# A change to a kernel

A Trainium2 kernel in Tile for eight cores. Each change is traced through the code before it is run; then its result is given, and at the end why.

## The inputs

From the reference program:

~~~python
D_MODEL = 1024
BATCH = 1
SEQ = 1024
DEPTH = 1
MIX_WIDTH = D_MODEL
CONV_WIDTH = MIX_WIDTH // 2
CONV_GROUPS = 8
CONV_GROUP_DIM = CONV_WIDTH // CONV_GROUPS
CONV_K = 3
SB_WIDTH = MIX_WIDTH - CONV_WIDTH
SB_HEADS = 8
SB_HEAD_DIM = SB_WIDTH // SB_HEADS
Q_BLOCK = 128
PROJ_WIDTH = 3 * CONV_WIDTH + 3 * SB_WIDTH
N_GROUPS = 4
EXPERTS_PER_GROUP = 8
N_EXPERTS = N_GROUPS * EXPERTS_PER_GROUP
TOP_K = 2
D_EXPERT = D_MODEL // 2
DISPATCH_BLOCK = 256
EPS = 1e-6
kernel_name = "hymba_conv_stickbreak_hiermoe"
_drawn_inputs = setup_float32
def setup_float32(seed: int = 0) -> dict:
    key = jax.random.key(0)
    ks = jax.random.split(key, 20)
    f32 = jnp.float32
    nrm = lambda k, shape, s: jax.random.normal(k, shape, f32) * s
    gain = lambda k, shape: 1.0 + 0.02 * jax.random.normal(k, shape, f32)
    return {
        "x": jax.random.normal(ks[0], (BATCH, SEQ, D_MODEL), f32),
        "norm_mix_w": gain(ks[1], (DEPTH, D_MODEL)),
        "w_in": nrm(ks[2], (DEPTH, D_MODEL, PROJ_WIDTH), D_MODEL ** -0.5),
        "conv_w": nrm(ks[3], (DEPTH, CONV_K, CONV_WIDTH), CONV_K ** -0.5),
        "q_norm_w": gain(ks[4], (DEPTH, SB_HEAD_DIM)),
        "k_norm_w": gain(ks[5], (DEPTH, SB_HEAD_DIM)),
        "group_norm_conv_w": gain(ks[6], (DEPTH, CONV_GROUPS, CONV_GROUP_DIM)),
        "group_norm_attn_w": gain(ks[7], (DEPTH, SB_HEADS, SB_HEAD_DIM)),
        "w_out": nrm(ks[8], (DEPTH, MIX_WIDTH, D_MODEL), MIX_WIDTH ** -0.5),
        "norm_ffn_w": gain(ks[9], (DEPTH, D_MODEL)),
        "w_group": nrm(ks[10], (DEPTH, D_MODEL, N_GROUPS), D_MODEL ** -0.5),
        "b_group": nrm(ks[11], (DEPTH, N_GROUPS), 0.01),
        "w_expert": nrm(ks[12], (DEPTH, D_MODEL, N_EXPERTS), D_MODEL ** -0.5),
        "b_expert": nrm(ks[13], (DEPTH, N_EXPERTS), 0.01),
        "w1": nrm(ks[14], (DEPTH, N_EXPERTS, D_MODEL, D_EXPERT), D_MODEL ** -0.5),
        "w3": nrm(ks[15], (DEPTH, N_EXPERTS, D_MODEL, D_EXPERT), D_MODEL ** -0.5),
        "w2": nrm(ks[16], (DEPTH, N_EXPERTS, D_EXPERT, D_MODEL), D_EXPERT ** -0.5),
    }
def setup_float32(seed=0):
    import zlib
    import numpy as np
    out = dict(_drawn_inputs(seed))
    spreads = {}
    factors = {'q_norm_w': 4.857,
     'k_norm_w': 4.541,
     'group_norm_conv_w': 3.256,
     'group_norm_attn_w': 3.355,
     'norm_ffn_w': 3.024,
     'b_group': 6.345,
     'b_expert': 5.432}
    for name, (base, spread) in spreads.items():
        noise = np.random.default_rng([zlib.crc32(name.encode()), seed]).standard_normal(out[name].shape)
        drawn = base * np.exp(spread * noise) if base else spread * noise
        out[name] = __import__('jax').numpy.asarray(drawn.astype(out[name].dtype))
    for name, factor in factors.items():
        out[name] = (out[name] * factor).astype(out[name].dtype)
    return out
def setup_inputs():
    return {k: jnp.asarray(v).astype(jnp.bfloat16) for k, v in setup_float32(0).items()}
~~~

## The kernel

This version passes the check below.

~~~python
import concourse.bass as bass
import concourse.tile as tile
from concourse import mybir
BF = mybir.dt.bfloat16
F32 = mybir.dt.float32
I32 = mybir.dt.int32
F16 = mybir.dt.float16
ALU = mybir.AluOpType
ACTF = mybir.ActivationFunctionType
AX = mybir.AxisListType
GROUPS = [list(range(8))]
EPS = 1e-6
C8 = ("core_a", "core_b", "hbm")
JT = 3
JC = JT * 128
def input_shard_spec():
    return {
        "conv_w": (None, None, C8),
        "group_norm_conv_w": (None, C8, None),
        "group_norm_attn_w": (None, C8, None),
        "w1": (None, C8, None, None),
        "w3": (None, C8, None, None),
        "w2": (None, ("core_a", "core_b"), None, "hbm"),
    }
def kernel(tc, ins, outs):
    nc = tc.nc
    out = outs[0]
    x = ins["x"][0]
    w_in = ins["w_in"][0]
    w_out = ins["w_out"][0]
    pid = nc.sync.partition_id()
    xh_dram = nc.dram_tensor("xh_all", [1024, 1024], BF)
    cpool_cm = tc.sbuf_pool(name="const", bufs=1)
    cp = cpool_cm.__enter__()
    wpool_cm = tc.sbuf_pool(name="weights", bufs=1)
    wp = wpool_cm.__enter__()
    front_cm = tc.sbuf_pool(name="front", bufs=1)
    fp = front_cm.__enter__()
    work_cm = tc.sbuf_pool(name="work", bufs=2)
    wk = work_cm.__enter__()
    win = fp.tile([128, 8, 384], BF, name="win")
    seg = [1536, 2048, 0, 512, 1024, 2560]
    w2t = wp.tile([128, 8, 4, 512], BF, name="w2t")
    w2f = w2t[:].rearrange("p e m f -> p (e m f)")
    xt = [w2f[:, i * 1024:(i + 1) * 1024] for i in range(8)]
    rows = cp.tile([24, 128], BF, name="rows")
    brow = cp.tile([1, 512], BF, name="brow")
    nc.sync.dma_start(out=xt[0], in_=x[0:128, :])
    for s, b in enumerate(seg):
        nc.sync.dma_start(
            out=win[:, :, s * 64:(s + 1) * 64],
            in_=w_in[:, bass.ds(pid * 64 + b, 64)].rearrange("(k p) c -> p k c", p=128),
        )
    nc.scalar.dma_start(out=rows[0:8, :], in_=ins["norm_mix_w"][0].rearrange("(k p) -> k p", p=128))
    nc.scalar.dma_start(out=rows[8:16, :], in_=ins["norm_ffn_w"][0].rearrange("(k p) -> k p", p=128))
    nc.scalar.dma_start(out=rows[16:17, 0:64], in_=ins["group_norm_conv_w"][0])
    nc.scalar.dma_start(out=rows[16:17, 64:128], in_=ins["group_norm_attn_w"][0])
    nc.scalar.dma_start(out=brow[0:1, 0:64], in_=ins["conv_w"][0, 1:2, :])
    nc.scalar.dma_start(out=brow[0:1, 64:128], in_=ins["conv_w"][0, 0:1, :])
    nc.scalar.dma_start(out=brow[0:1, 128:192], in_=ins["conv_w"][0, 2:3, :])
    nc.scalar.dma_start(out=brow[0:1, 192:256], in_=ins["q_norm_w"][:, :])
    nc.scalar.dma_start(out=brow[0:1, 256:320], in_=ins["k_norm_w"][:, :])
    nc.scalar.dma_start(out=brow[0:1, 320:324], in_=ins["b_group"][:, :])
    nc.scalar.dma_start(out=brow[0:1, 324:356], in_=ins["b_expert"][:, :])
    for i in range(1, 8):
        nc.sync.dma_start(out=xt[i], in_=x[i * 128:(i + 1) * 128, :])
    wout = wp.tile([128, 8, 1024], BF, name="wout")
    nc.sync.dma_start(out=wout[0:64], in_=w_out[0:512, :].rearrange("(c p) d -> p c d", p=64))
    nc.sync.dma_start(out=wout[64:128], in_=w_out[512:1024, :].rearrange("(c p) d -> p c d", p=64))
    wr = cp.tile([128, 8, 36], BF, name="wr")
    nc.scalar.dma_start(out=wr[:, :, 0:4], in_=ins["w_group"][0].rearrange("(k p) c -> p k c", p=128))
    nc.scalar.dma_start(out=wr[:, :, 4:36], in_=ins["w_expert"][0].rearrange("(k p) c -> p k c", p=128))
    xown = cp.tile([128, 1024], BF, name="xown")
    nc.sync.dma_start(out=xown[:], in_=x[bass.ds(pid * 128, 128), :])
    w1s, w3s, w2s = [], [], []
    w13 = wp.tile([128, 8, 8, 512], BF, name="w13")
    for e in range(4):
        a = w13[:, 2 * e]
        b = w13[:, 2 * e + 1]
        w1s.append(a)
        w3s.append(b)
        nc.sync.dma_start(out=a, in_=ins["w1"][0, e].rearrange("(k p) h -> p k h", p=128))
        nc.sync.dma_start(out=b, in_=ins["w3"][0, e].rearrange("(k p) h -> p k h", p=128))
    for e in range(4, 8):
        nc.sync.dma_start(out=w2t[:, e], in_=ins["w2"][0, e].rearrange("(k p) h -> p k h", p=128))
    pidv = nc.vector.partition_id()
    zb = cp.tile([128, 128], BF, name="zb")
    nc.gpsimd.memset(zb[:], 0.0)
    ob = cp.tile([128, 128], BF, name="ob")
    nc.gpsimd.memset(ob[:], 1.0)
    zf = cp.tile([128, 128], F32, name="zf")
    nc.gpsimd.memset(zf[:], 0.0)
    def diag(name, base, src, dt):
        t = cp.tile([128, 128], dt, name=name)
        nc.gpsimd.affine_select(out=t[:], in_=src[:], pattern=[[1, 128]], compare_op=ALU.not_equal,
                                fill=1.0, base=base, channel_multiplier=-1)
        return t
    identb = diag("identb", 0, zb, BF)
    identf = diag("identf", 0, zf, F32)
    S1 = diag("S1", -1, zb, BF)
    S2 = diag("S2", -2, zb, BF)
    E1 = diag("E1", 127, zb, BF)
    E2 = diag("E2", 126, zb, BF)
    maskb = cp.tile([128, 128], BF, name="maskb")
    nc.gpsimd.affine_select(out=maskb[:], in_=zb[:], pattern=[[-1, 128]], compare_op=ALU.is_gt,
                            fill=-30000.0, base=0, channel_multiplier=1)
    tri = cp.tile([128, 128], BF, name="tri")
    nc.gpsimd.affine_select(out=tri[:], in_=ob[:], pattern=[[1, 128]], compare_op=ALU.is_gt,
                            fill=0.0, base=0, channel_multiplier=-1)
    iota16 = cp.tile([128, JC], F16, name="iota16")
    nc.gpsimd.iota(iota16[:], pattern=[[1, JC]], base=0, channel_multiplier=0, allow_small_or_imprecise_dtypes=True)
    pidx = cp.tile([128, 1], F32, name="pidx")
    nc.gpsimd.iota(pidx[:], pattern=[[1, 1]], base=0, channel_multiplier=1, allow_small_or_imprecise_dtypes=True)
    tbase = cp.tile([128, 8], F32, name="tbase")
    nc.gpsimd.iota(tbase[:], pattern=[[128, 8]], base=0, channel_multiplier=0, allow_small_or_imprecise_dtypes=True)
    mhalf = cp.tile([128, 8], F32, name="mhalf")
    nc.gpsimd.memset(mhalf[:], -0.5)
    def rsq(dst, src):
        n = src.shape[-1]
        nc.gpsimd.tensor_tensor(out=dst, in0=src, in1=mhalf[:, 0:n], op=ALU.pow)
    ps_cm = tc.psum_pool(name="psA", bufs=1)
    pp = ps_cm.__enter__()
    vecs = cp.tile([128, 24], F32, name="vecs")
    pv = pp.tile([128, 512], F32, name="small", bufs=2)
    nc.tensor.matmul(pv[:, 0:17], rows[0:17, :], identb[0:17, 0:17], start=True, stop=True)
    nc.vector.tensor_copy(out=vecs[:, 0:17], in_=pv[:, 0:17])
    bc = cp.tile([128, 512], F32, name="bc")
    pb = pp.tile([128, 512], F32, name="small", bufs=2)
    nc.tensor.matmul(pb[:, 0:356], ob[0:1, :], brow[0:1, 0:356], start=True, stop=True)
    nc.vector.tensor_copy(out=bc[:, 0:356], in_=pb[:, 0:356])
    gqk = cp.tile([128, 64], F32, name="gqk")
    nc.vector.tensor_mul(out=gqk[:], in0=bc[:, 192:256], in1=bc[:, 256:320])
    w3c = bc[:, 0:192].rearrange("p (i c) -> p i c", i=3)
    gn = vecs[:, 16:17]
    Wh = fp.tile([128, 8, 384], BF, name="Wh")
    Wl = fp.tile([128, 8, 384], BF, name="Wl")
    for k in range(8):
        nc.scalar.activation(out=Wh[:, k], in_=win[:, k], func=ACTF.Copy, scale=vecs[:, k:k + 1])
        nc.vector.scalar_tensor_tensor(out=Wl[:, k], in0=win[:, k], scalar=vecs[:, k:k + 1], in1=Wh[:, k],
                                       op0=ALU.mult, op1=ALU.subtract)
    wrg = cp.tile([128, 8, 36], F32, name="wrg")
    for k in range(8):
        nc.gpsimd.tensor_scalar(out=wrg[:, k], in0=wr[:, k], scalar1=vecs[:, 8 + k:9 + k], scalar2=None, op0=ALU.mult)
    QKT = fp.tile([128, 8, 3, 128], BF, name="QKT")
    ytx = cp.tile([128, 8, 256], BF, name="ytx")
    yrx = cp.tile([128, 8, 256], BF, name="yrx")
    msx = fp.tile([128, 8], F32, name="msx")
    rstd = fp.tile([128, 8], F32, name="rstd")
    Ths, Tls, dvs, prs_, yns, scs = [], [], [], [], [], []
    def stats(lo, hi):
        for i in range(lo, hi):
            jx = wk.tile([128, 1024], BF, name="jx", bufs=1)
            nc.scalar.activation(out=jx[:], in_=xt[i], func=ACTF.Square, scale=1.0 / 32, accum_out=msx[:, i:i + 1])
        nc.gpsimd.tensor_scalar(out=msx[:, lo:hi], in0=msx[:, lo:hi], scalar1=EPS, scalar2=None, op0=ALU.add)
        rsq(rstd[:, lo:hi], msx[:, lo:hi])
    def project(i):
        pT = pp.tile([128, 8, 128], BF, name="pT")
        for k in range(8):
            nc.tensor.transpose(pT[:, k], xt[i][:, k * 128:(k + 1) * 128], identb[:])
        xT = wk.tile([128, 8, 128], BF, name="xT")
        nc.vector.tensor_copy(out=xT[:], in_=pT[:])
        pj = pp.tile([128, 384], F32, name="pj")
        for k in range(8):
            nc.tensor.matmul(pj[:], xT[:, k], Wh[:, k], start=(k == 0), stop=False)
        for k in range(8):
            nc.tensor.matmul(pj[:], xT[:, k], Wl[:, k], start=False, stop=(k == 7))
        pr = wk.tile([128, 576], F32, name="pr", bufs=3)
        nc.scalar.activation(out=pr[:, 0:384], in_=pj[:], func=ACTF.Copy, scale=rstd[:, i:i + 1])
        prs_.append(pr)
    def prepare(i):
        pr = prs_[i]
        st = wk.tile([128, 2], F32, name="st")
        sq = wk.tile([128, 2, 64], F32, name="sq")
        for a in range(2):
            nc.vector.tensor_tensor_reduce(out=sq[:, a], in0=pr[:, a * 64:a * 64 + 64], in1=pr[:, a * 64:a * 64 + 64],
                                           scale=1.0 / 64, scalar=EPS, op0=ALU.mult, op1=ALU.add, accum_out=st[:, a:a + 1])
        rqk = wk.tile([128, 2], F32, name="rqk")
        rsq(rqk[:], st[:])
        qk = wk.tile([128, 3, 128], BF, name="qk")
        nc.vector.tensor_scalar(out=qk[:, 0, 0:64], in0=pr[:, 0:64], scalar1=rqk[:, 0:1], scalar2=None, op0=ALU.mult)
        kn = wk.tile([128, 64], F32, name="kn")
        nc.vector.scalar_tensor_tensor(out=kn[:], in0=pr[:, 64:128], scalar=rqk[:, 1:2], in1=gqk[:],
                                       op0=ALU.mult, op1=ALU.mult)
        nc.vector.scalar_tensor_tensor(out=qk[:, 0, 64:128], in0=pr[:, 0:64], scalar=rqk[:, 0:1], in1=qk[:, 0, 0:64],
                                       op0=ALU.mult, op1=ALU.subtract)
        knb = kn[:].unsqueeze(1).broadcast_to([128, 2, 64])
        nc.vector.tensor_copy(out=qk[:, 1].rearrange("p (a d) -> p a d", a=2), in_=knb)
        nc.vector.tensor_sub(out=qk[:, 2].rearrange("p (a d) -> p a d", a=2), in0=knb,
                             in1=qk[:, 1].rearrange("p (a d) -> p a d", a=2))
        pq = pp.tile([128, 3, 128], BF, name="small", bufs=2)
        for a in range(3):
            nc.tensor.transpose(pq[:, a], qk[:, a], identb[:])
        nc.scalar.copy(out=QKT[:, i], in_=pq[:])
        u = wk.tile([128, 64], F32, name="u")
        nc.gpsimd.tensor_mul(out=u[:], in0=pr[:, 192:256], in1=pr[:, 256:320])
        nc.gpsimd.tensor_mul(out=pr[:, 384:576].rearrange("p (i c) -> p i c", i=3), in0=w3c,
                             in1=u[:].unsqueeze(1).broadcast_to([128, 3, 64]))
        Th = fp.tile([128, 192], BF, name=f"Th{i % 4}")
        Tl = fp.tile([128, 192], BF, name=f"Tl{i % 4}")
        nc.gpsimd.tensor_copy(out=Th[:], in_=pr[:, 320:512])
        nc.vector.tensor_sub(out=Tl[:], in0=pr[:, 320:512], in1=Th[:])
        sh = pp.tile([128, 128], F32, name="small", bufs=2)
        nc.tensor.matmul(sh[:], S1[:], Th[:, 0:128], start=True, stop=False)
        if i > 0:
            nc.tensor.matmul(sh[:], E1[:], Ths[-1][:, 0:128], start=False, stop=False)
            nc.tensor.matmul(sh[:], E1[:], Tls[-1][:, 0:128], start=False, stop=False)
            nc.tensor.matmul(sh[:, 64:128], E2[:], Ths[-1][:, 128:192], start=False, stop=False, skip_group_check=True)
            nc.tensor.matmul(sh[:, 64:128], E2[:], Tls[-1][:, 128:192], start=False, stop=False, skip_group_check=True)
        nc.tensor.matmul(sh[:, 64:128], S2[:], Th[:, 128:192], start=False, stop=False, skip_group_check=True)
        nc.tensor.matmul(sh[:, 64:128], S2[:], Tl[:, 128:192], start=False, stop=False, skip_group_check=True)
        nc.tensor.matmul(sh[:], S1[:], Tl[:, 0:128], start=False, stop=True)
        Ths.append(Th)
        Tls.append(Tl)
        dvf = wk.tile([128, 64], F32, name="dvf")
        nc.vector.tensor_sub(out=dvf[:], in0=sh[:, 0:64], in1=pr[:, 320:384])
        dv = fp.tile([128, 2, 64], BF, name=f"dv{i}")
        nc.gpsimd.tensor_copy(out=dv[:, 0], in_=dvf[:])
        nc.gpsimd.tensor_sub(out=dv[:, 1], in0=dvf[:], in1=dv[:, 0])
        dvs.append(dv)
        yn = wk.tile([128, 128], F32, name="yn", bufs=3)
        sc = wk.tile([128, 2], F32, name="sc", bufs=3)
        nc.vector.tensor_add(out=yn[:, 0:64], in0=sh[:, 64:128], in1=pr[:, 512:576])
        nc.gpsimd.tensor_mul(out=yn[:, 0:64], in0=yn[:, 0:64], in1=pr[:, 128:192])
        sq3 = wk.tile([128, 64], F32, name="sq3")
        nc.vector.tensor_tensor_reduce(out=sq3[:], in0=yn[:, 0:64], in1=yn[:, 0:64], scale=1.0 / 64, scalar=EPS,
                                       op0=ALU.mult, op1=ALU.add, accum_out=sc[:, 0:1])
        yns.append(yn)
        scs.append(sc)
    def attend(i):
        n = (i + 1) * 128
        chunks = [(512, n), (0, 512)] if n > 512 else [(0, n)]
        Pt = wk.tile([128, 1024], F32, name="Pt")
        hi = wk.tile([128, 1024], BF, name="hi")
        lo = wk.tile([128, 1024], BF, name="lo")
        op = pp.tile([128, 192], F32, name="op")
        o = op[:, 0:64]
        nb = i + 1
        done = 0
        for ci, (lo_k, hi_k) in enumerate(chunks):
            m = hi_k - lo_k
            ka, kb_ = lo_k // 128, hi_k // 128
            z = pp.tile([128, 512], F32, name="z", bufs=2)
            qs = QKT[:, i, 0]
            zz = z[:, 0:m].rearrange("p (t s) -> p t s", s=128)
            nc.tensor.matmul(zz, qs, QKT[:, ka:kb_, 1], start=True, stop=False)
            if hi_k == n:
                nc.tensor.matmul(z[:, m - 128:m], identb[:], maskb[:], start=False, stop=False, skip_group_check=True)
            nc.tensor.matmul(zz, qs, QKT[:, ka:kb_, 2], start=False, stop=True)
            kap = wk.tile([128, 512], F32, name="kap")
            nc.scalar.activation(out=kap[:, 0:m], in_=z[:, 0:m], func=ACTF.Sigmoid, scale=-0.125)
            init = 1.0 if ci == 0 else Pt[:, hi_k:hi_k + 1]
            nc.vector.tensor_tensor_scan(out=Pt[:, lo_k:hi_k][:, ::-1], data0=kap[:, 0:m][:, ::-1],
                                         data1=kap[:, 0:m][:, ::-1], initial=init, op0=ALU.mult, op1=ALU.bypass)
            pt = pp.tile([128, 512], F32, name="pt")
            for kb in range(m // 128):
                nc.tensor.transpose(pt[:, kb * 128:(kb + 1) * 128], Pt[:, lo_k + kb * 128:lo_k + (kb + 1) * 128], identf[:])
            nc.scalar.activation(out=hi[:, lo_k:hi_k], in_=pt[:, 0:m], func=ACTF.Copy, bias=-1.0)
            nc.vector.scalar_tensor_tensor(out=lo[:, lo_k:hi_k], in0=pt[:, 0:m], scalar=1.0, in1=hi[:, lo_k:hi_k],
                                           op0=ALU.subtract, op1=ALU.subtract)
            for kb in range(ka, kb_):
                hs_ = hi[:, kb * 128:(kb + 1) * 128]
                nc.tensor.matmul(o, hs_, dvs[kb][:, 0], start=(done == 0), stop=False)
                nc.tensor.matmul(o, hs_, dvs[kb][:, 1], start=False, stop=False)
                nc.tensor.matmul(o, lo[:, kb * 128:(kb + 1) * 128], dvs[kb][:, 0], start=False, stop=(done == nb - 1))
                done += 1
        yn, sc = yns[i], scs[i]
        jo = wk.tile([128, 64], F32, name="jo")
        nc.scalar.copy(out=yn[:, 64:128], in_=o)
        nc.vector.tensor_tensor_reduce(out=jo[:], in0=yn[:, 64:128], in1=yn[:, 64:128], scale=1.0 / 64, scalar=EPS,
                                       op0=ALU.mult, op1=ALU.add, accum_out=sc[:, 1:2])
        rc = wk.tile([128, 2], F32, name="rc")
        rsq(rc[:], sc[:])
        ynn = wk.tile([128, 128], F32, name="ynn")
        nc.vector.tensor_tensor(out=ynn[:].rearrange("p (a d) -> p a d", a=2), in0=yn[:].rearrange("p (a d) -> p a d", a=2),
                                in1=rc[:].unsqueeze(2).broadcast_to([128, 2, 64]), op=ALU.mult)
        py = op[:, 64:192]
        nc.tensor.transpose(py, ynn[:], identf[:])
        nc.scalar.activation(out=ytx[:, i, 0:128], in_=py, func=ACTF.Copy, scale=gn)
        nc.vector.scalar_tensor_tensor(out=ytx[:, i, 128:256], in0=py, scalar=gn, in1=ytx[:, i, 0:128],
                                       op0=ALU.mult, op1=ALU.subtract)
    stats(0, 1)
    project(0)
    prepare(0)
    stats(1, 2)
    project(1)
    prepare(1)
    stats(2, 4)
    for i in range(8):
        if i == 1:
            stats(4, 8)
        if i + 2 < 8:
            project(i + 2)
            prepare(i + 2)
        attend(i)
    ps_cm.__exit__(None, None, None)
    with tc.collective(replica_groups=GROUPS, shared_outs=[yrx[:]], sems=1) as cc:
        inc = cc.remote_dma_broadcast_einops(yrx[:], ytx[:], remote_sem=cc.sems[0], rearrange="R p S f -> S p R f")
        cc.wait_inc(cc.sems[0], inc, acquire=[yrx[:]])
    for e in (2, 3, 1, 0):
        nc.sync.dma_start(out=w2t[:, e], in_=ins["w2"][0, e].rearrange("(k p) h -> p k h", p=128))
    work_cm.__exit__(None, None, None)
    front_cm.__exit__(None, None, None)
    mid_cm = tc.sbuf_pool(name="mid", bufs=1)
    mp = mid_cm.__enter__()
    psb_cm = tc.psum_pool(name="psB", bufs=1)
    pq = psb_cm.__enter__()
    xp = pq.tile([128, 1024], F32, name="xp")
    for h in range(2):
        for r in range(8):
            for l in range(2):
                nc.tensor.matmul(xp[:, h * 512:(h + 1) * 512], yrx[:, r, l * 128:(l + 1) * 128],
                                 wout[:, r, h * 512:(h + 1) * 512], start=(r == 0 and l == 0), stop=(r == 7 and l == 1))
    X1A = mp.tile([128, 2112], F32, name="X1A")
    x1 = X1A[:, 0:1024]
    x1T = X1A[:, 1024:2048].rearrange("p (k t) -> p k t", k=8)
    ss2 = mp.tile([128, 2], F32, name="ss2")
    jk = mp.tile([128, 1024], BF, name="jk")
    pl = pq.tile([128, 36], F32, name="pl")
    for h in range(2):
        sl = slice(h * 512, (h + 1) * 512)
        nc.vector.tensor_add(out=x1[:, sl], in0=xp[:, sl], in1=xown[:, sl])
        nc.scalar.activation(out=jk[:, sl], in_=x1[:, sl], func=ACTF.Square, scale=1.0 / 32, accum_out=ss2[:, h:h + 1])
        pT2 = pq.tile([128, 4, 128], F32, name=f"pT2_{h}")
        for k in range(4):
            nc.tensor.transpose(pT2[:, k], x1[:, (4 * h + k) * 128:(4 * h + k + 1) * 128], identf[:])
        if h == 0:
            nc.vector.tensor_copy(out=x1T[:, 0:4], in_=pT2[:])
        else:
            nc.scalar.copy(out=x1T[:, 4:8], in_=pT2[:])
    for k in range(8):
        nc.tensor.matmul(pl[:], x1T[:, k], wrg[:, k], start=(k == 0), stop=(k == 7))
    ms2 = mp.tile([128, 1], F32, name="ms2")
    nc.vector.scalar_tensor_tensor(out=ms2[:], in0=ss2[:, 0:1], scalar=EPS, in1=ss2[:, 1:2], op0=ALU.add, op1=ALU.add)
    r2 = mp.tile([128, 1], F32, name="r2")
    rsq(r2[:], ms2[:])
    rms2 = mp.tile([128, 1], F32, name="rms2")
    nc.vector.reciprocal(out=rms2[:], in_=r2[:])
    xh = mp.tile([128, 1024], BF, name="xh")
    nc.vector.tensor_scalar(out=xh[:], in0=x1, scalar1=r2[:, 0:1], scalar2=None, op0=ALU.mult)
    with tc.collective(replica_groups=GROUPS, shared_outs=[xh_dram[:]], sems=1) as cc:
        inc = cc.remote_dma_broadcast_einops(xh_dram[:], xh[:], remote_sem=cc.sems[0], repeat="R p f -> S (R p) f")
        cc.wait_inc(cc.sems[0], inc, acquire=[xh_dram[:]])
    lg = mp.tile([128, 36], F32, name="lg")
    nc.vector.scalar_tensor_tensor(out=lg[:], in0=pl[:], scalar=r2[:, 0:1], in1=bc[:, 320:356], op0=ALU.mult, op1=ALU.add)
    gmx = mp.tile([128, 1], F32, name="gmx")
    nc.vector.tensor_reduce(out=gmx[:], in_=lg[:, 0:4], axis=AX.X, op=ALU.max)
    gs = mp.tile([128, 4], F32, name="gs")
    nc.vector.tensor_scalar(out=gs[:], in0=lg[:, 0:4], scalar1=gmx[:, 0:1], scalar2=None, op0=ALU.subtract)
    gmask = mp.tile([128, 4], F32, name="gmask")
    nc.vector.tensor_scalar(out=gmask[:], in0=gs[:], scalar1=0.0, scalar2=None, op0=ALU.is_ge)
    sg1 = mp.tile([128, 4], F32, name="sg1")
    nc.scalar.activation(out=sg1[:], in_=gs[:], func=ACTF.Sigmoid)
    sg2 = mp.tile([128, 4], F32, name="sg2")
    nc.scalar.activation(out=sg2[:], in_=gs[:], func=ACTF.Sigmoid, scale=-1.0)
    nc.vector.reciprocal(out=sg2[:], in_=sg2[:])
    gx = mp.tile([128, 4], F32, name="gx")
    gsum = mp.tile([128, 1], F32, name="gsum")
    nc.vector.tensor_tensor_reduce(out=gx[:], in0=sg1[:], in1=sg2[:], scale=1.0, scalar=0.0, op0=ALU.mult, op1=ALU.add,
                                   accum_out=gsum[:])
    pg = mp.tile([128, 1], F32, name="pg")
    nc.vector.reciprocal(out=pg[:], in_=gsum[:])
    gneg = mp.tile([128, 4], F32, name="gneg")
    nc.vector.tensor_scalar(out=gneg[:], in0=gmask[:], scalar1=1.0, scalar2=1e30, op0=ALU.subtract, op1=ALU.mult)
    elm = mp.tile([128, 4, 8], F32, name="elm")
    nc.vector.tensor_tensor(out=elm[:], in0=lg[:, 4:36].rearrange("p (g e) -> p g e", g=4),
                            in1=gneg[:].unsqueeze(2).broadcast_to([128, 4, 8]), op=ALU.add)
    mx8 = mp.tile([128, 8], F32, name="mx8")
    nc.vector.max(out=mx8[:], in_=elm[:].rearrange("p g e -> p (g e)"))
    vs = mp.tile([128, 1], F32, name="vs")
    nc.vector.scalar_tensor_tensor(out=vs[:], in0=mx8[:, 0:1], scalar=-1.0, in1=mx8[:, 1:2], op0=ALU.mult, op1=ALU.subtract)
    sel = mp.tile([128, 32], F32, name="sel")
    elf = elm[:].rearrange("p g e -> p (g e)")
    nc.vector.tensor_scalar(out=sel[:], in0=elf, scalar1=mx8[:, 1:2], scalar2=pg[:, 0:1], op0=ALU.is_ge, op1=ALU.mult)
    elc = mp.tile([128, 32], F32, name="elc")
    nc.vector.tensor_scalar(out=elc[:], in0=elf, scalar1=-1e4, scalar2=None, op0=ALU.max)
    ge = mp.tile([128, 32], F32, name="ge")
    nc.scalar.activation(out=ge[:], in_=elc[:], func=ACTF.Sigmoid, scale=2.0, bias=vs[:, 0:1])
    itx = mp.tile([128, 8, 8], F32, name="itx")
    irx = mp.tile([128, 8, 8], F32, name="irx")
    nc.vector.memset(itx[:], 0.0)
    nc.vector.tensor_tensor(out=itx[:, :, 0:4], in0=ge[:].rearrange("p (s e) -> p s e", s=8),
                            in1=sel[:].rearrange("p (s e) -> p s e", s=8), op=ALU.mult)
    nc.vector.tensor_copy(out=itx[:, :, 4:5].rearrange("p (g b) o -> p g (b o)", g=4),
                          in_=gmask[:].unsqueeze(2).broadcast_to([128, 4, 2]))
    nc.vector.tensor_copy(out=itx[:, :, 5:6].rearrange("p s o -> p (s o)"), in_=rms2[:, 0:1].broadcast_to([128, 8]))
    for s in range(1, 8, 2):
        nc.vector.memset(itx[:, s, 6:7], 1.0)
    with tc.collective(replica_groups=GROUPS, shared_outs=[irx[:]], sems=1) as cc:
        inc = cc.remote_dma_broadcast_einops(irx[:], itx[:], remote_sem=cc.sems[0], rearrange="R p S f -> S p R f")
        cc.wait_inc(cc.sems[0], inc, acquire=[irx[:]])
    info = mp.tile([128, 8, 8], F32, name="info")
    nc.vector.tensor_copy(out=info[:], in_=irx[:])
    mk = mp.tile([128, 8, 5], BF, name="mk")
    nc.vector.tensor_scalar(out=mk[:], in0=info[:, :, 0:5], scalar1=0.0, scalar2=None, op0=ALU.is_gt)
    ppos = pq.tile([128, 8, 5], F32, name="ppos")
    mkf = mk[:].rearrange("p t c -> p (t c)")
    nc.tensor.matmul(ppos[:].rearrange("p t c -> p (t c)"), zb[:], mkf, start=True, stop=False)
    for t in range(7):
        nc.tensor.matmul(ppos[:, t + 1:8, :], ob[:], mk[:, t:t + 1, :].broadcast_to([128, 7 - t, 5]),
                         start=False, stop=False, skip_group_check=True)
    nc.tensor.matmul(ppos[:].rearrange("p t c -> p (t c)"), tri[:], mkf, start=False, stop=True)
    pos = mp.tile([128, 8, 5], F32, name="pos")
    mneg = mp.tile([128, 8, 5], F32, name="mneg")
    nc.vector.tensor_scalar(out=mneg[:], in0=mk[:], scalar1=1.0, scalar2=-2000.0, op0=ALU.subtract, op1=ALU.mult)
    nc.vector.tensor_tensor(out=pos[:], in0=ppos[:], in1=mneg[:], op=ALU.add)
    tokc = mp.tile([128, 8, 2], BF, name="tokc")
    nc.gpsimd.tensor_copy(out=tokc[:, :, 0:1].rearrange("p t o -> p (t o)"), in_=tbase[:])
    nc.gpsimd.tensor_copy(out=tokc[:, :, 1:2].rearrange("p t o -> p (t o)"), in_=pidx[:, 0:1].broadcast_to([128, 8]))
    cols = mp.tile([128, 5, 8, 6], BF, name="cols")
    nc.gpsimd.tensor_copy(out=cols[:, :, :, 0:2], in_=tokc[:].unsqueeze(1).broadcast_to([128, 5, 8, 2]))
    for e in range(4):
        nc.vector.tensor_copy(out=cols[:, e, :, 2], in_=info[:, :, e])
        nc.vector.tensor_sub(out=cols[:, e, :, 3], in0=info[:, :, e], in1=cols[:, e, :, 2])
        nc.gpsimd.tensor_copy(out=cols[:, e, :, 4], in_=pos[:, :, 4])
        nc.gpsimd.tensor_sub(out=cols[:, e, :, 5], in0=pos[:, :, 4], in1=cols[:, e, :, 4])
    nc.gpsimd.memset(cols[:, 4, :, 2], 1.0)
    nc.gpsimd.tensor_copy(out=cols[:, 4, :, 4], in_=info[:, :, 5])
    nc.gpsimd.tensor_sub(out=cols[:, 4, :, 5], in0=info[:, :, 5], in1=cols[:, 4, :, 4])
    nc.gpsimd.memset(cols[:, 4, :, 3], 0.0)
    OHA = mp.tile([128, 4096 + 8 * JC], BF, name="OHA")
    OH = OHA[:, 0:4096].rearrange("p (e t s) -> p e t s", e=4, t=8)
    OHG = OHA[:, 4096:].rearrange("p (t s) -> p t s", t=8)
    for e in range(4):
        for t in range(8):
            nc.vector.tensor_scalar(out=OH[:, e, t], in0=iota16[:, 0:128], scalar1=pos[:, t, e:e + 1], scalar2=None, op0=ALU.is_equal)
    for t in range(8):
        nc.gpsimd.tensor_scalar(out=OHG[:, t], in0=iota16[:], scalar1=pos[:, t, 4:5], scalar2=None, op0=ALU.is_equal)
    meta = mp.tile([128, 4, 6], F32, name="meta")
    mi = mp.tile([128, 4], I32, name="mi")
    smeta = mp.tile([128, 4, 3], F32, name="smeta")
    Xg = [mp.tile([128, 1024], BF, name=f"Xg{e}") for e in range(4)]
    hx = [mp.tile([128, 516], BF, name=f"hx{e}") for e in range(4)]
    hr = [wout[:].rearrange("p c d -> p (c d)")[:, 0:4128].rearrange("p (r f) -> p r f", r=8),
          OHA[:, 0:4128].rearrange("p (r f) -> p r f", r=8)]
    hr.append(X1A[:, 0:2064].bitcast(BF).rearrange("p (r f) -> p r f", r=8))
    hr.append(mp.tile([128, 8, 516], BF, name="hr3")[:])
    hs = [mp.tile([128, 2, 516], BF, name=f"hs{e}") for e in range(4)]
    Wc = [mp.tile([128, JC], BF, name=f"Wc{e}") for e in range(8)]
    for e in range(4):
        pm = pq.tile([128, 6], F32, name="pm")
        for t in range(8):
            nc.tensor.matmul(pm[:], OH[:, e, t], cols[:, e, t], start=(t == 0), stop=(t == 7))
        nc.vector.tensor_copy(out=meta[:, e], in_=pm[:])
        nc.vector.tensor_tensor(out=smeta[:, e], in0=meta[:, e, 0:6:2], in1=meta[:, e, 1:6:2], op=ALU.add)
        nc.vector.tensor_copy(out=mi[:, e:e + 1], in_=smeta[:, e, 0:1])
        nc.gpsimd.indirect_dma_start(out=Xg[e][:], out_offset=None, in_=xh_dram[:],
                                     in_offset=bass.IndirectOffsetOnAxis(ap=mi[:, e:e + 1], axis=0),
                                     bounds_check=1023, oob_is_err=False)
        nc.vector.tensor_copy(out=hx[e][:, 512:516], in_=meta[:, e, 2:6])
    gm = mp.tile([128, JT, 6], F32, name="gm")
    gsm = mp.tile([128, JT, 3], F32, name="gsm")
    gi = mp.tile([128, JT], I32, name="gi")
    sidx = mp.tile([128, JT], I32, name="sidx")
    sidf = mp.tile([128, JT], F32, name="sidf")
    srx = mp.tile([128, 8, JT], I32, name="srx")
    gif = mp.tile([128, JT], F32, name="gif")
    xj = [mp.tile([128, 512], BF, name=f"xj{j}") for j in range(JT)]
    xh_half = xh_dram[:].rearrange("t (h f) -> (t h) f", h=2)
    for j in range(JT):
        pm = pq.tile([128, 6], F32, name="pm")
        for t in range(8):
            nc.tensor.matmul(pm[:], OHG[:, t, j * 128:(j + 1) * 128], cols[:, 4, t], start=(t == 0), stop=(t == 7))
        nc.vector.tensor_copy(out=gm[:, j], in_=pm[:])
        nc.vector.tensor_tensor(out=gsm[:, j], in0=gm[:, j, 0:6:2], in1=gm[:, j, 1:6:2], op=ALU.add)
        nc.vector.scalar_tensor_tensor(out=gif[:, j:j + 1], in0=gsm[:, j, 0:1], scalar=2.0, in1=info[:, 0, 6:7],
                                       op0=ALU.mult, op1=ALU.add)
        nc.vector.tensor_copy(out=gi[:, j:j + 1], in_=gif[:, j:j + 1])
        nc.vector.tensor_scalar(out=sidf[:, j:j + 1], in0=gsm[:, j, 1:2], scalar1=1.0, scalar2=-4096.0, op0=ALU.subtract, op1=ALU.mult)
        nc.vector.tensor_add(out=sidf[:, j:j + 1], in0=sidf[:, j:j + 1], in1=gsm[:, j, 0:1])
        nc.vector.tensor_copy(out=sidx[:, j:j + 1], in_=sidf[:, j:j + 1])
        nc.gpsimd.indirect_dma_start(out=xj[j][:], out_offset=None, in_=xh_half,
                                     in_offset=bass.IndirectOffsetOnAxis(ap=gi[:, j:j + 1], axis=0),
                                     bounds_check=2047, oob_is_err=False)
    with tc.collective(replica_groups=GROUPS, shared_outs=[srx[:]], sems=1) as cc:
        inc = cc.remote_dma_broadcast_einops(srx[:], sidx[:], remote_sem=cc.sems[0], repeat="R p f -> S p R f")
        cc.wait_inc(cc.sems[0], inc, acquire=[srx[:]])
    psb_cm.__exit__(None, None, None)
    ex_cm = tc.sbuf_pool(name="ex", bufs=2)
    ep = ex_cm.__enter__()
    psc_cm = tc.psum_pool(name="psC", bufs=1)
    pc = psc_cm.__enter__()
    gfb = vecs[:, 8:16].unsqueeze(2).broadcast_to([128, 8, 128])
    prx = w13[:, 0:3].rearrange("p j k h -> p j (k h)")
    prs = [prx[:, j].rearrange("p (r f) -> p r f", r=8) for j in range(JT)]
    w2b = [w2t[:, e] for e in range(8)]
    with tc.collective(replica_groups=GROUPS, shared_outs=hr, sems=4) as cc:
        for e in range(4):
            pg_ = pc.tile([128, 8, 128], BF, name="t")
            for k in range(8):
                nc.tensor.transpose(pg_[:, k], Xg[e][:, k * 128:(k + 1) * 128], identb[:])
            xgT = ep.tile([128, 8, 128], BF, name="xgT")
            nc.vector.tensor_tensor(out=xgT[:], in0=pg_[:], in1=gfb, op=ALU.mult)
            pa = pc.tile([128, 4, 128], F32, name="a")
            pb2 = pc.tile([128, 4, 128], F32, name="b")
            for w, ps in ((w1s[e], pa), (w3s[e], pb2)):
                for m in range(4):
                    for k in range(8):
                        nc.tensor.matmul(ps[:, m], w[:, k, m * 128:(m + 1) * 128], xgT[:, k], start=(k == 0), stop=(k == 7))
            sa = ep.tile([128, 4, 128], BF, name="sa")
            nc.scalar.activation(out=sa[:], in_=pa[:], func=ACTF.Silu)
            nc.vector.tensor_tensor(out=hx[e][:, 0:512].rearrange("p (m t) -> p m t", m=4), in0=sa[:], in1=pb2[:], op=ALU.mult)
            inc = cc.remote_dma_broadcast_einops(hr[e], hx[e][:], remote_sem=cc.sems[e], repeat="R p f -> S p R f")
            cc.wait_inc(cc.sems[e], inc, acquire=[hr[e]])
    pbuf = [mp.tile([128, 512], BF, name=f"pbuf{j}") for j in range(JT)]
    Ys = []
    pair0 = pidv // 2 * 2
    for e in range(4):
        nc.vector.tensor_copy(out=hs[e][:], in_=hr[e][:, bass.ds(pair0, 2), :])
        for s in range(2):
            sm = ep.tile([128, 2], F32, name="sm")
            nc.vector.tensor_tensor(out=sm[:], in0=hs[e][:, s, 512:516:2], in1=hs[e][:, s, 513:516:2], op=ALU.add)
            nc.vector.tensor_scalar(out=Wc[2 * e + s][:], in0=iota16[:], scalar1=sm[:, 1:2], scalar2=sm[:, 0:1],
                                    op0=ALU.is_equal, op1=ALU.mult)
            py = pc.tile([128, 512], F32, name="y", bufs=2)
            for m in range(4):
                nc.tensor.matmul(py[:], hs[e][:, s, m * 128:(m + 1) * 128], w2b[4 * s + e][:, m], start=(m == 0), stop=(m == 3))
            Y = Xg[e][:, s * 512:(s + 1) * 512]
            nc.scalar.copy(out=Y, in_=py[:])
            Ys.append(Y)
    out2 = out[0]
    prev = None
    with tc.collective(replica_groups=GROUPS, shared_outs=[t for t in prs], sems=JT) as cc:
        for j in range(JT):
            cmb = pc.tile([128, 512], F32, name="cmb", bufs=2)
            for q in range(8):
                nc.tensor.matmul(cmb[:], Wc[q][:, j * 128:(j + 1) * 128], Ys[q], start=(q == 0), stop=(q == 7))
            nc.vector.scalar_tensor_tensor(out=pbuf[j][:], in0=xj[j][:], scalar=gsm[:, j, 2:3], in1=cmb[:],
                                           op0=ALU.mult, op1=ALU.add)
            inc = cc.remote_dma_broadcast_einops(prs[j], pbuf[j][:], remote_sem=cc.sems[j], repeat="R p f -> S p R f")
            cc.wait_inc(cc.sems[j], inc, acquire=[prs[j]])
    ws = []
    for j in range(JT):
        for g in range(4):
            wi = nc.gpsimd.indirect_dma_start(out=out2, out_offset=bass.IndirectOffsetOnAxis(ap=srx[:, 2 * g, j:j + 1], axis=0),
                                              in_=prx[:, j, g * 1024:(g + 1) * 1024], in_offset=None, bounds_check=1023,
                                              oob_is_err=False)
            for p in ws:
                tc.declare_no_dep(wi.ins, p.ins, reason="the rows of two tiles are disjoint")
            ws.append(wi)
    for cm in (psc_cm, ex_cm, mid_cm, wpool_cm, cpool_cm):
        cm.__exit__(None, None, None)
~~~

## The check

Each version is built for the chip and then run in the instruction-level simulator with its race detector on. The run must end, and the outputs must be finite and agree with the reference within bounds. A version can fail by a data race, a semaphore race, a deadlock, NaN or inf, wrong values, a read of memory that it has not written, or a refusal by the build. The simulator fills memory that was never written with NaN and refuses most reads of bytes that still belong to an earlier tile. Tile gives a tile its slot at its first write; tiles of one tag take their slots in the order in which the code first writes them, while other ready work may be reordered; a deadlock over slots is found when the kernel is built.

## Change 1, to the kernel above

~~~diff
--- before.py
+++ after.py
@@ -121,11 +121,11 @@
     ps_cm = tc.psum_pool(name="psA", bufs=1)
     pp = ps_cm.__enter__()
     vecs = cp.tile([128, 24], F32, name="vecs")
-    pv = pp.tile([128, 512], F32, name="small", bufs=2)
+    pv = pp.tile([128, 512], F32, name="small", bufs=3)
     nc.tensor.matmul(pv[:, 0:17], rows[0:17, :], identb[0:17, 0:17], start=True, stop=True)
     nc.vector.tensor_copy(out=vecs[:, 0:17], in_=pv[:, 0:17])
     bc = cp.tile([128, 512], F32, name="bc")
-    pb = pp.tile([128, 512], F32, name="small", bufs=2)
+    pb = pp.tile([128, 512], F32, name="small", bufs=3)
     nc.tensor.matmul(pb[:, 0:356], ob[0:1, :], brow[0:1, 0:356], start=True, stop=True)
     nc.vector.tensor_copy(out=bc[:, 0:356], in_=pb[:, 0:356])
     gqk = cp.tile([128, 64], F32, name="gqk")
@@ -154,17 +154,17 @@
         nc.gpsimd.tensor_scalar(out=msx[:, lo:hi], in0=msx[:, lo:hi], scalar1=EPS, scalar2=None, op0=ALU.add)
         rsq(rstd[:, lo:hi], msx[:, lo:hi])
     def project(i):
-        pT = pp.tile([128, 8, 128], BF, name="pT")
+        pT = pp.tile([128, 8, 128], BF, name="big", bufs=3)
         for k in range(8):
             nc.tensor.transpose(pT[:, k], xt[i][:, k * 128:(k + 1) * 128], identb[:])
         xT = wk.tile([128, 8, 128], BF, name="xT")
         nc.vector.tensor_copy(out=xT[:], in_=pT[:])
-        pj = pp.tile([128, 384], F32, name="pj")
+        pj = pp.tile([128, 384], F32, name="big", bufs=3)
         for k in range(8):
             nc.tensor.matmul(pj[:], xT[:, k], Wh[:, k], start=(k == 0), stop=False)
         for k in range(8):
             nc.tensor.matmul(pj[:], xT[:, k], Wl[:, k], start=False, stop=(k == 7))
-        pr = wk.tile([128, 576], F32, name="pr", bufs=3)
+        pr = wk.tile([128, 576], F32, name="pr", bufs=4)
         nc.scalar.activation(out=pr[:, 0:384], in_=pj[:], func=ACTF.Copy, scale=rstd[:, i:i + 1])
         prs_.append(pr)
     def prepare(i):
@@ -187,7 +187,7 @@
         nc.vector.tensor_copy(out=qk[:, 1].rearrange("p (a d) -> p a d", a=2), in_=knb)
         nc.vector.tensor_sub(out=qk[:, 2].rearrange("p (a d) -> p a d", a=2), in0=knb,
                              in1=qk[:, 1].rearrange("p (a d) -> p a d", a=2))
-        pq = pp.tile([128, 3, 128], BF, name="small", bufs=2)
+        pq = pp.tile([128, 3, 128], BF, name="small", bufs=3)
         for a in range(3):
             nc.tensor.transpose(pq[:, a], qk[:, a], identb[:])
         nc.scalar.copy(out=QKT[:, i], in_=pq[:])
@@ -199,7 +199,7 @@
         Tl = fp.tile([128, 192], BF, name=f"Tl{i % 4}")
         nc.gpsimd.tensor_copy(out=Th[:], in_=pr[:, 320:512])
         nc.vector.tensor_sub(out=Tl[:], in0=pr[:, 320:512], in1=Th[:])
-        sh = pp.tile([128, 128], F32, name="small", bufs=2)
+        sh = pp.tile([128, 128], F32, name="small", bufs=3)
         nc.tensor.matmul(sh[:], S1[:], Th[:, 0:128], start=True, stop=False)
         if i > 0:
             nc.tensor.matmul(sh[:], E1[:], Ths[-1][:, 0:128], start=False, stop=False)
@@ -217,8 +217,8 @@
         nc.gpsimd.tensor_copy(out=dv[:, 0], in_=dvf[:])
         nc.gpsimd.tensor_sub(out=dv[:, 1], in0=dvf[:], in1=dv[:, 0])
         dvs.append(dv)
-        yn = wk.tile([128, 128], F32, name="yn", bufs=3)
-        sc = wk.tile([128, 2], F32, name="sc", bufs=3)
+        yn = wk.tile([128, 128], F32, name="yn", bufs=8)
+        sc = wk.tile([128, 2], F32, name="sc", bufs=8)
         nc.vector.tensor_add(out=yn[:, 0:64], in0=sh[:, 64:128], in1=pr[:, 512:576])
         nc.gpsimd.tensor_mul(out=yn[:, 0:64], in0=yn[:, 0:64], in1=pr[:, 128:192])
         sq3 = wk.tile([128, 64], F32, name="sq3")
@@ -232,14 +232,14 @@
         Pt = wk.tile([128, 1024], F32, name="Pt")
         hi = wk.tile([128, 1024], BF, name="hi")
         lo = wk.tile([128, 1024], BF, name="lo")
-        op = pp.tile([128, 192], F32, name="op")
+        op = pp.tile([128, 192], F32, name="small", bufs=3)
         o = op[:, 0:64]
         nb = i + 1
         done = 0
         for ci, (lo_k, hi_k) in enumerate(chunks):
             m = hi_k - lo_k
             ka, kb_ = lo_k // 128, hi_k // 128
-            z = pp.tile([128, 512], F32, name="z", bufs=2)
+            z = pp.tile([128, 512], F32, name="big", bufs=3)
             qs = QKT[:, i, 0]
             zz = z[:, 0:m].rearrange("p (t s) -> p t s", s=128)
             nc.tensor.matmul(zz, qs, QKT[:, ka:kb_, 1], start=True, stop=False)
@@ -251,7 +251,7 @@
             init = 1.0 if ci == 0 else Pt[:, hi_k:hi_k + 1]
             nc.vector.tensor_tensor_scan(out=Pt[:, lo_k:hi_k][:, ::-1], data0=kap[:, 0:m][:, ::-1],
                                          data1=kap[:, 0:m][:, ::-1], initial=init, op0=ALU.mult, op1=ALU.bypass)
-            pt = pp.tile([128, 512], F32, name="pt")
+            pt = pp.tile([128, 512], F32, name="pt", bufs=2)
             for kb in range(m // 128):
                 nc.tensor.transpose(pt[:, kb * 128:(kb + 1) * 128], Pt[:, lo_k + kb * 128:lo_k + (kb + 1) * 128], identf[:])
             nc.scalar.activation(out=hi[:, lo_k:hi_k], in_=pt[:, 0:m], func=ACTF.Copy, bias=-1.0)
@@ -285,12 +285,15 @@
     project(1)
     prepare(1)
     stats(2, 4)
+    for i in range(2, 3):
+        if i == 3:
+            stats(4, 8)
+        project(i)
+        prepare(i)
     for i in range(8):
-        if i == 1:
-            stats(4, 8)
-        if i + 2 < 8:
-            project(i + 2)
-            prepare(i + 2)
+        if i + 3 < 8:
+            project(i + 3)
+            prepare(i + 3)
         attend(i)
     ps_cm.__exit__(None, None, None)
     with tc.collective(replica_groups=GROUPS, shared_outs=[yrx[:]], sems=1) as cc:
~~~

### Trace

1. The diff, hunk by hunk.
 - `pv`, `pb`: tag `small` goes from 2 to 3 PSUM slots.
 - `pT`, `pj`: moved from their own tags to a shared tag `big`, `bufs=3`. `pr`: 3 to 4 slots.
 - `pq`, `sh`: `small` with 3 slots.
 - `yn`, `sc`: 3 to 8 slots.
 - `op`: moves to `small`. `z`: moves to `big`. `pt`: 1 to 2 slots.
 - Driver: a new loop `for i in range(2, 3)` containing `if i == 3: stats(4, 8)`. The main loop drops its `if i == 1: stats(4, 8)` and runs `project(i + 3)`, `prepare(i + 3)` ahead of `attend(i)`.

2. PSUM banks. Does psA still fit in 8 banks of 2 KiB? Before: `small` 2, `pT` 1, `pj` 1, `op` 1, `z` 2, `pt` 1, which is 8. After: `small` 3, `big` 3, `pt` 2, which is 8. The widest `big` tiles are `pT` at 8·128·2 = 2048 bytes and `z` at 512·4 = 2048 bytes; `pj` takes 1536. The widest `small` tile is `pv` at 2048. Each tile is one bank. The sum closes at 8 of 8.

3. SBUF, added in bytes per partition while const, weights, front and work are all open.
 - const: `rows` 256, `brow` 1024, `wr` 576, `xown` 2048, `zb`, `ob` and `zf` 1024, `identb` and `identf` 768, the four shifts 1024, `maskb` and `tri` 512, `iota16` 768, `pidx`, `tbase` and `mhalf` about 96 padded, `vecs` 96, `bc` 2048, `gqk` 256, `wrg` 1152, `ytx` and `yrx` 8192. Sum 19840.
 - weights: `w2t` 32768, `wout` 16384, `w13` 65536. Sum 114688.
 - front: `win`, `Wh`, `Wl` 18432, `QKT` 6144, `msx` and `rstd` 64, eight `Th`/`Tl` tiles 3072, eight `dv` tiles 2048. Sum 29760.
 - work: `jx` 2048, `xT` 4096, `pr` 4·2304 = 9216, `st` 64, `sq` 1024, `rqk` 64, `qk` 1536, `kn`, `u`, `dvf`, `sq3` and `jo` 2560, `yn` 8·512 = 4096, `sc` 256, `Pt` 8192, `hi`, `lo` and `kap` 12288, `rc` 64, `ynn` 1024. Sum 46528.
 The total is 210816. The Trainium skill, on its SBUF page, gives about 208 KiB usable on trn2, which is 212992. With small tiles counted at 32 bytes, about 2,000 bytes remain, so this fits narrowly.

4. Can the shared tags deadlock? Requests for `big` come in code order: `pT`, `pj` for each `project`, then one or two `z` for each `attend`. `pT` is freed by `nc.vector.tensor_copy(out=xT[:], in_=pT[:])`, which needs no other PSUM tile. `pj` is freed by the `pr` activation. `z` is freed by the `Sigmoid` into `kap`. None of these waits on a later `big` tile, so the chain moves.
 For `small`, `pq` and `sh` of `prepare(i + 3)` are written before `op` of `attend(i)`. `pq` is freed by the copy into `QKT`, and `sh` by `dvf` and the `yn` add. `op` stays live through the last `ytx` write, and nothing in `attend` needs another `small` tile. No cycle appears.

5. Does the deeper lookahead break a rotating SBUF tile? At main trip i=0, `project(3)` and `prepare(3)` run before `attend(0)`, so `yns[0]` must survive four first writes. `yn` and `sc` now have 8 slots for 8 tiles, so none is reused. `pr` is last read inside its own `prepare`, so 4 slots suffice. `Th{i % 4}` at i=4 reuses the name of i=0, whose last reader is `Ths[-1]` in `prepare(1)`, which comes earlier in the code. `dv{i}` is distinct per i. Closed.

6. Does `op` in a `small` slot share a bank with another live accumulation? Each tile owns a whole bank. In `op`, the `py` transpose covers columns 64:192 and follows the finished group in `o`. The Trainium skill says on its PSUM page that a clearing matmul affects the `has_written` bits and not the data, so `o` in columns 0:64 keeps its values. The group in `o` has also ended at `stop=(done == nb - 1)`. Closed.

7. Who now writes `rstd`? The only writer is `rsq(rstd[:, lo:hi], msx[:, lo:hi])` inside `stats`, and the calls are:
 - `stats(0, 1)`: column 0.
 - `stats(1, 2)`: column 1.
 - `stats(2, 4)`: columns 2 and 3.
 - the new loop: `range(2, 3)` yields only i=2, so `if i == 3` is false and `stats(4, 8)` is not called.
 - the main loop: its `if i == 1: stats(4, 8)` is deleted and nothing stands in its place.
 Could one call still be reached? The remaining guarded call sits in a loop whose only value is 2. That leaves columns 4 to 7 of `msx` and `rstd` without a writer anywhere.

8. Who reads those columns? `project` runs `nc.scalar.activation(out=pr[:, 0:384], in_=pj[:], func=ACTF.Copy, scale=rstd[:, i:i + 1])`. The trips are:
 - preloop, i=2: `project(2)` reads column 2, written.
 - main i=0: `project(3)` reads column 3, written.
 - main i=1: `project(4)` reads column 4, never written.
 - main i=2, 3, 4: `project(5)`, `project(6)`, `project(7)` read columns 5, 6 and 7, never written.
 - main i=5: 5 + 3 = 8, so there is no further projection.

9. Could these bytes hold some finite older value? `rstd` is a tile of the `front` pool, opened on top of const and weights before any pool has been closed. No earlier tile owned those bytes, and no instruction writes columns 4:8. They therefore hold the simulator's NaN fill. Tile derives its waits from recorded accesses, and a region with no writer simply produces no dependency for this read, so the schedule can be built. `project(4)` then takes a `[128,1]` scale that was never produced.

10. What follows from it? `pr[:, 0:384]` for block 4 feeds `qk`, `kn`, `u`, `Th` and from there `QKT`, `dv4` and `yn`. Every later query block and the exchanged `ytx` would be spoiled. The origin remains the read in `project(4)`, and no operation before it is disturbed.

11. The remaining deletions: `stats(4, 8)` also held the `Square` passes over `xt[4]` to `xt[7]`. Their absence leaves `xt` read only by the transposes. The later loads into `w2t[:, e]` for e in 0..3 still follow those reads in the code, so no new overwrite hazard arises. No semaphore code changes.

12. Weighing. Space, banks, slots and accumulation close. One fault is certain on every schedule: columns 4 to 7 of `rstd` are read by `project(4)` to `project(7)` with no writer, because the guard `i == 3` cannot hold in `range(2, 3)`. The first event is a read of never-written memory. The forecast is a failure by an unwritten read, with a NaN report as the nearest alternative label.

Verdict before the run: it reads memory that it has not written, or goes out of bounds (chance of passing: 2 in 100).

### Result

The version read memory that it had not written, or went out of bounds.

~~~text
concourse.bass_interp.WorkerFailure: Worker process crashed during simulation: 1 (exit code 1), 2 (exit code 1), 3 (exit code 1), 4 (exit code 1), 5 (exit code 1), 6 (exit code 1), 7 (exit code 1), 8 (exit code 1)
Worker 1 raised RuntimeError: Attempt to read data for sbuf tensor rstd_248 (id: 39) accessed memory that's uninitialized
(The other workers' errors are in this exception's `raised`, and on stderr.)
~~~

## Trying a fix

Steps 7 and 8 found this fault. The uninitialized `rstd_248` (id: 39) named by worker 1 is `rstd`, whose columns 4 to 7 lost their writer when `stats(4, 8)` fell behind `i == 3` in `range(2, 3)`. The call must run before `project(4)`, at main trip 1.

~~~diff
--- before.py
+++ after.py
@@ -287,9 +287,9 @@
     stats(2, 4)
     for i in range(2, 3):
-        if i == 3:
-            stats(4, 8)
         project(i)
         prepare(i)
     for i in range(8):
+        if i == 1:
+            stats(4, 8)
         if i + 3 < 8:
             project(i + 3)
~~~

`stats(4, 8)` now runs once, before `project(4)` reads column 4, so all eight columns of `rstd` have a writer. It adds no slot, since `jx` keeps its one slot. PSUM stays at 8 of 8 banks. What remains is the narrow SBUF margin, about 2,000 bytes by the trace's count, and the shared slots of `small` and `big`, whose releases show no cycle. The failed run already got past the build, so a pass is likely. Chance of passing: 92 in 100.

The patched version passed the check.

The run confirms that the read of unwritten `rstd` is gone and shows no second fault; the patched version was not run on a chip. The patch cures the fault: it gives columns 4 to 7 their writer and keeps the change's lookahead of three blocks, its slots and its shared tags. It gives up only a guard that could not hold. The call could equally stand directly after `stats(2, 4)`.

## Why change 1 failed

The deciding rule comes from the check: bytes must be written before they are read. Before the change, the main loop's `if i == 1: stats(4, 8)` ran ahead of `project(3)`, and `project(4)` came only at trip 2, so every column of `rstd` was written before `project` read it.

On a chip (not run) the code alone shows harm: blocks 4 to 7 would be scaled by whatever those bytes held, not by their row statistics.

The trace in hindsight. The forecast was right, by the real cause. Steps 7 and 8 decided it. The message settles step 9's claim that the bytes were unwritten; it does not name the reading instruction, but the `scale` operand in `project` is the only reader of `rstd`.

Step 3's "Sum 19840" recounts from its own listed entries: 256+1024+576+2048+1024+768+1024+512+768+96+96+2048+256+1152+8192 = 19840, with one 96 for the three small tiles and one for `vecs`. With the other three sums, "The total is 210816" stands, and the build accepted the space.

The `op` reasoning in step 6, the slot order in step 4 and the tile lifetimes in step 5 are borne out in so far as the patched version, with the same tags, slots and lookahead, passed. One count in step 5 is off: before `attend(0)` four `yn` tiles are first written, but the first of them is `yns[0]` itself, so it must survive three later first writes, and its conclusion stands. Step 11's "read only by the transposes" holds for `xt[4]` to `xt[7]`; the remaining `stats` calls still read `xt[0]` to `xt[3]`. No second fault showed in the patched run. Step 9's sentence on how Tile derives waits rests on how Tile works, not on the message.

To carry over. When a software-pipelined prologue is deepened and a guarded producer call moves into it, run the loop's actual range against the guard, and list every column the remaining calls write before the first consumer reads it.
